# A change to a kernel

A Trainium2 kernel in raw Bass. Each change is traced through the code before it is run; then its result is given, and at the end why.

## The inputs

From the reference program:

~~~python
D_MODEL = 1024
BATCH = 1
SEQ = 256
DEPTH = 2
N_A_LAYERS = DEPTH // 2
N_B_LAYERS = DEPTH - N_A_LAYERS
N_DENSE = (DEPTH + 1) // 2
N_MOE = DEPTH // 2
D_RNN = D_MODEL
N_LRU_BLOCKS = 8
LRU_BW = D_RNN // N_LRU_BLOCKS
CONV_W = 4
LRU_C = 8.0
N_HEADS = 16
HEAD_DIM = 64
D_ATTN = N_HEADS * HEAD_DIM
Q_BLOCK = 128
D_FF = 2816
N_EXPERTS = 8
TOP_K = 2
D_EXP = 3584
EPS = 1e-6
kernel_name = "yoco_rglru_fox_moe_hybrid"
_drawn_inputs = setup_inputs
def setup_inputs(seed: int = 0) -> dict:
    key = jax.random.key(seed)
    ks = jax.random.split(key, 24)
    f32 = jnp.float32
    def nrm(k, shape, fan_in):
        return jax.random.normal(k, shape, f32) * (fan_in ** -0.5)
    x = jax.random.normal(ks[0], (BATCH, SEQ, D_MODEL), f32)
    norm_g = 1.0 + 0.02 * jax.random.normal(ks[1], (DEPTH, 2, D_MODEL), f32)
    lru_w_in = nrm(ks[2], (N_A_LAYERS, D_MODEL, 2 * D_RNN), D_MODEL)
    lru_conv_w = nrm(ks[3], (N_A_LAYERS, CONV_W, D_RNN), CONV_W)
    lru_conv_b = 0.02 * jax.random.normal(ks[4], (N_A_LAYERS, D_RNN), f32)
    lru_gate_w = nrm(ks[5], (N_A_LAYERS, 2, N_LRU_BLOCKS, LRU_BW, LRU_BW), LRU_BW)
    lru_gate_b = 0.1 * jax.random.normal(ks[6], (N_A_LAYERS, 2, D_RNN), f32)
    u = jax.random.uniform(ks[7], (N_A_LAYERS, D_RNN), f32, minval=0.9, maxval=0.999)
    s = u ** (1.0 / LRU_C)
    lru_lambda = jnp.log(s) - jnp.log1p(-s)
    lru_w_out = nrm(ks[8], (N_A_LAYERS, D_RNN, D_MODEL), D_RNN)
    kv_norm_g = 1.0 + 0.02 * jax.random.normal(ks[9], (D_MODEL,), f32)
    w_kvf = nrm(ks[10], (D_MODEL, 2 * D_ATTN + N_HEADS), D_MODEL)
    b_f = 3.0 + 0.5 * jax.random.normal(ks[11], (N_HEADS,), f32)
    fox_w_qg = nrm(ks[12], (N_B_LAYERS, D_MODEL, 2 * D_ATTN), D_MODEL)
    fox_w_o = nrm(ks[13], (N_B_LAYERS, D_ATTN, D_MODEL), D_ATTN)
    mlp_w_gu = nrm(ks[14], (N_DENSE, D_MODEL, 2 * D_FF), D_MODEL)
    mlp_w_down = nrm(ks[15], (N_DENSE, D_FF, D_MODEL), D_FF)
    moe_router = nrm(ks[16], (N_MOE, D_MODEL, N_EXPERTS), D_MODEL)
    moe_w_gu = nrm(ks[17], (N_MOE, N_EXPERTS, D_MODEL, 2 * D_EXP), D_MODEL)
    moe_w_down = nrm(ks[18], (N_MOE, N_EXPERTS, D_EXP, D_MODEL), D_EXP)
    final_norm_g = 1.0 + 0.02 * jax.random.normal(ks[19], (D_MODEL,), f32)
    return {"x": x, "norm_g": norm_g, "lru_w_in": lru_w_in, "lru_conv_w": lru_conv_w,
            "lru_conv_b": lru_conv_b, "lru_gate_w": lru_gate_w, "lru_gate_b": lru_gate_b,
            "lru_lambda": lru_lambda, "lru_w_out": lru_w_out, "kv_norm_g": kv_norm_g,
            "w_kvf": w_kvf, "b_f": b_f, "fox_w_qg": fox_w_qg, "fox_w_o": fox_w_o,
            "mlp_w_gu": mlp_w_gu, "mlp_w_down": mlp_w_down, "moe_router": moe_router,
            "moe_w_gu": moe_w_gu, "moe_w_down": moe_w_down, "final_norm_g": final_norm_g}
def setup_inputs(seed=0):
    import zlib
    import numpy as np
    out = dict(_drawn_inputs(seed))
    spreads = {}
    factors = {'kv_norm_g': 3.728, 'final_norm_g': 2.83}
    for name, (base, spread) in spreads.items():
        noise = np.random.default_rng([zlib.crc32(name.encode()), seed]).standard_normal(out[name].shape)
        drawn = base * np.exp(spread * noise) if base else spread * noise
        out[name] = __import__('jax').numpy.asarray(drawn.astype(out[name].dtype))
    for name, factor in factors.items():
        out[name] = (out[name] * factor).astype(out[name].dtype)
    return out
~~~

## The kernel

This version passes the check below. Parts that the changes do not touch are left out, as marked.

~~~python
from contextlib import ExitStack
import concourse.bass as bass
from concourse import mybir
P = 128
D = 1024
T = 256
NT = T // P
KD = D // P
NHEADS = 16
HD = D // NHEADS
D_FF = 2816
D_EXP = 3584
NE = 8
EPS = 1e-6
LRU_C = 8.0
CONV_W = 4
NEG = -1e30
UW = 2048
RAW = 6
SPL = 3
HALF = D // 2
U_XB, U_GB, U_OUT = 0, 4, 8
PAIRS = D_FF // (2 * P)
U_FF = 12
U_K = U_FF + 3 * PAIRS
U_V, U_Q, U_G, U_O = U_K + 4, U_K + 8, U_K + 12, U_K + 16
U_MOE = U_O + 4
CH = D_EXP // 512
JU = 6 * CH
J6 = JU // RAW
R_NORM, R_KVN, R_CB, R_CW, R_GB, R_LAM, R_END = 0, 32, 40, 48, 80, 96, 104
SLOT_COLS = 2 * NE + 1
def yoco_kernel(nc, x_in, norm_g, lru_w_in, lru_conv_w, lru_conv_b, lru_gate_w, lru_gate_b, lru_lambda,
                lru_w_out, kv_norm_g, w_kvf, b_f, fox_w_qg, fox_w_o, mlp_w_gu, mlp_w_down,
                moe_router, moe_w_gu, moe_w_down, final_norm_g, cf_dram, out):
    f32, f32r, bf16, i32 = mybir.dt.float32, mybir.dt.float32r, mybir.dt.bfloat16, mybir.dt.int32
    ALU, ACT, AX = mybir.AluOpType, mybir.ActivationFunctionType, mybir.AxisListType
    ctx = ExitStack()
    with ctx:
        def sb(name, shape, dt=f32, into=ctx):
            return into.enter_context(nc.sbuf_tensor(name, shape, dt))
        def sem(name):
            return ctx.enter_context(nc.semaphore(name))
# ... lines 44 to 48 left out
        alt_hi = sb("alt_hi", [P, KD, T], f32r)
        alt_lo = sb("alt_lo", [P, KD, T], f32r)
        x = sb("x", [P, NT, D])
        xs = sb("xs", [P, NT, D])
        ident = sb("ident", [P, P])
        ident_bf = sb("ident_bf", [P, P], bf16)
        ones = sb("ones", [P, P])
        upto = sb("upto", [P, P])
        before = sb("before", [P, P])
        maskf = sb("maskf", [P, P])
        mask_bf = sb("mask_bf", [P, P], bf16)
        iota = sb("iota", [P, P])
        rows = sb("rows", [P, P])
        cols = sb("cols", [P, R_END])
        wf_raw = sb("wf_raw", [P, KD, NHEADS])
        wf_hi = sb("wf_hi", [P, KD, NHEADS], f32r)
        wf_lo = sb("wf_lo", [P, KD, NHEADS], f32r)
        rt_raw = sb("rt_raw", [P, KD, NE])
        rt_hi = sb("rt_hi", [P, KD, NE], f32r)
        rt_lo = sb("rt_lo", [P, KD, NE], f32r)
        bf_bc = sb("bf_bc", [P, NHEADS])
        ss = sb("ss", [P, 5, NT])
        msq = sb("msq", [P, 5, NT])
        rstd = sb("rstd", [P, 5, NT])
        neghalf = sb("neghalf", [P, NT])
        lam_s = sb("lam_s", [P, 8, KD])
        m4ls = sb("m4ls", [P, KD])
        f_s = sb("f_s", [P, 9, NT * NHEADS])
        c_t = sb("c_t", [P, NT, NHEADS])
        c_T = sb("c_T", [NHEADS, T])
        negmax = sb("negmax", [P, 2, NT])
        psums = sb("psums", [P, 2, NT])
        pinv = sb("pinv", [P, 2, NT])
        route = sb("route", [P, 12, NT, NE])
        top8 = sb("top8", [P, NT, 8])
        rcol = sb("rcol", [P, 8, NT])
# ... lines 85 to 97 left out
        with ExitStack() as att:
            k_T = sb("k_T", [P, KD, T], f32, att)
            q_T = sb("q_T", [P, KD, T], f32, att)
            v_sb = sb("v_sb", [P, NT, D], f32, att)
            c_bc = sb("c_bc", [P, NHEADS, T], f32, att)
            prob = sb("prob", [P, 2, 3 * P], f32, att)
            prob_T = sb("prob_T", [P, 2, 3 * P], f32, att)
        tg = th
        with ExitStack() as ffn:
# ... lines 107 to 116 left out
        bank = [ctx.enter_context(nc.psum_tensor(f"bank{i}", [P, 512], f32)) for i in range(8)]
        raw_full = [sem(f"raw_full{i}") for i in range(RAW)]
        hi_done, lo_done, unit_used = sem("hi_done"), sem("lo_done"), sem("unit_used")
        x_loaded, rows_loaded, bcast_loaded, gatew_loaded = (sem(n) for n in ("x_loaded", "rows_loaded", "bcast_loaded", "gatew_loaded"))
        smallw_loaded, cf_stored, cbc_loaded, gfin_loaded, stored = (sem(n) for n in ("smallw_loaded", "cf_stored", "cbc_loaded", "gfin_loaded", "stored"))
        blank, consts, consts_v = sem("blank"), sem("consts"), sem("consts_v")
        rows_T, cols_ready = sem("rows_T"), sem("cols_ready")
        small_hi, small_lo = sem("small_hi"), sem("small_lo")
# ... lines 125 to 129 left out
        sig_done, tanh_done, bx_done, sqrt_done, gelu_done = (sem(n) for n in ("sig_done", "tanh_done", "bx_done", "sqrt_done", "gelu_done"))
        yl_ready, alt_hi_done, alt_lo_done, x_added = (sem(n) for n in ("yl_ready", "alt_hi_done", "alt_lo_done", "x_added"))
        silu_done, h_done, hid_hi_done, hid_lo_done = (sem(n) for n in ("silu_done", "h_done", "hid_hi_done", "hid_lo_done"))
        f_done, f_abs, f_exp, logf_ready, cf_done, cT_ready = (sem(n) for n in ("f_done", "f_abs", "f_exp", "logf_ready", "cf_done", "cT_ready"))
        k_ready, v_ready, q_ready, tg_ready = (sem(n) for n in ("k_ready", "v_ready", "q_ready", "tg_ready"))
        s_done, s_ready, p_exp, p_norm, pt_done, pt_ready, pv_done, o_ready = (sem(n) for n in ("s_done", "s_ready", "p_exp", "p_norm", "pt_done", "pt_ready", "pv_done", "o_ready"))
        logits_done, v1_ready, e_ready, mask_ready, rank_done, njobs_ready = (sem(n) for n in ("logits_done", "v1_ready", "e_ready", "mask_ready", "rank_done", "njobs_ready"))
# ... lines 137 to 141 left out
        def cols256(w, c):
            return w.rearrange("(k p) n -> p k n", p=P)[:, :, bass.ds(c * 256, 256)]
# ... lines 144 to 156 left out
        def _(sp):
            def load(u, n, width, src):
                if not (isinstance(n, int) and u + RAW * n < RAW):
                    sp.wait_ge(lo_done, units(u, n) - RAW + 1)
                dst = raw[:, u % RAW, :].rearrange("p (k n) -> p k n", n=width)
                sp.dma_start(dst, src).then_inc(raw_full[u % RAW], 16)
            for c in range(8):
                load(U_XB + c, 0, 256, cols256(w_in, c))
            for c in range(4):
                load(U_OUT + c, 0, HALF, square(w_out, c // 2, c % 2))
# ... lines 167 to 211 left out
        @block.gpsimd
        def _(pool):
            g = nc.gpsimd
            for row, src in ((R_NORM, norm_g.rearrange("l s (c p) -> (l s c) p", p=P)),
                             (R_KVN, kv_norm_g.rearrange("(c p) -> c p", p=P)),
                             (R_CB, lru_conv_b[0].rearrange("(c p) -> c p", p=P)),
                             (R_CW, lru_conv_w[0].rearrange("w (c p) -> (w c) p", p=P)),
                             (R_GB, lru_gate_b[0].rearrange("g (c p) -> (g c) p", p=P)),
                             (R_LAM, lru_lambda[0].rearrange("(c p) -> c p", p=P))):
                pool.dma_start(rows[row:row + src.shape[0], :], src).then_inc(rows_loaded, 16)
            g.memset(ident[:], 0.0).then_inc(blank, 1)
            g.memset(ones[:], 1.0).then_inc(blank, 1)
            g.memset(maskf[:], 0.0).then_inc(blank, 1)
# ... lines 225 to 228 left out
            pool.wait_ge(blank, 4)
            g.affine_select(out=ident[:], in_=ident[:], compare_op=ALU.not_equal, fill=1.0, base=0,
                            pattern=[[-1, P]], channel_multiplier=1).then_inc(consts, 1)
            g.affine_select(out=upto[:], in_=ones[:], compare_op=ALU.is_ge, fill=0.0, base=0,
                            pattern=[[1, P]], channel_multiplier=-1).then_inc(consts, 1)
            g.affine_select(out=before[:], in_=ones[:], compare_op=ALU.is_ge, fill=0.0, base=-1,
                            pattern=[[1, P]], channel_multiplier=-1).then_inc(consts, 1)
            g.affine_select(out=maskf[:], in_=maskf[:], compare_op=ALU.is_ge, fill=NEG, base=0,
                            pattern=[[-1, P]], channel_multiplier=1).then_inc(consts, 1)
            def norm_scale(n):
                pool.wait_ge(sq_act, n + 1)
                pool.wait_ge(sq_dve, n + 1)
                g.tensor_scalar(msq[:, n, :], ss[:, n, :], 1.0 / D, EPS, ALU.mult, ALU.add).then_inc(msq_ready, 1)
                pool.wait_ge(msq_ready, n + 1)
                g.tensor_tensor(rstd[:, n, :], msq[:, n, :], neghalf[:], ALU.pow).then_inc(rstd_ready, 1)
# ... lines 244 to 247 left out
                g.tensor_tensor(part, i_sb[:, j % 2, :, :], part, ALU.mult).then_inc(bx_done, 1)
            norm_scale(1)
            norm_scale(2)
            pool.wait_ge(cT_ready, 2)
            pool.dma_start(cf_dram, c_T[:]).then_inc(cf_stored, 16)
            pool.wait_ge(cf_stored, 16)
            pool.dma_start(c_bc[:].rearrange("p h t -> p (h t)"),
                           cf_dram.rearrange("h t -> (h t)").partition_broadcast(P)).then_inc(cbc_loaded, 16)
            norm_scale(3)
            pool.dma_start(gfin_bc[:], final_norm_g.partition_broadcast(P)).then_inc(gfin_loaded, 16)
            norm_scale(4)
        @block.scalar
        def _(act):
            a = nc.scalar
            act.dma_start(x[:, 0, :], x_in[0, 0:P, :]).then_inc(x_loaded, 16)
            act.dma_start(x[:, 1, :], x_in[0, P:T, :]).then_inc(x_loaded, 16)
            act.dma_start(gate_w[:, :, :], lru_gate_w[0].rearrange("g n d e -> d (g n) e")).then_inc(gatew_loaded, 16)
            act.dma_start(wf_raw[:], w_kvf.rearrange("(k p) n -> p k n", p=P)[:, :, 2 * D:]).then_inc(smallw_loaded, 16)
            act.dma_start(rt_raw[:], moe_router[0].rearrange("(k p) n -> p k n", p=P)).then_inc(smallw_loaded, 16)
            act.dma_start(bf_bc[:], b_f.partition_broadcast(P)).then_inc(bcast_loaded, 16)
            def split_hi(u, n=0):
                act.wait_ge(raw_full[u % RAW], raw_count(u, n))
                if not (isinstance(n, int) and u + RAW * n < SPL):
                    act.wait_ge(unit_used, units(u, n) - SPL + 1)
                a.activation(w_hi[:, u % SPL, :], raw[:, u % RAW, :], ACT.Copy).then_inc(hi_done, 1)
# ... lines 273 to 356 left out
            act.wait_ge(f_abs, 1)
            a.activation(f_s[:, 2, :], f_s[:, 1, :], ACT.Exp, scale=-1.0).then_inc(f_exp, 1)
            split_hi(U_K + SPL)
            for k in range(1, 16):
                if 1 <= k <= 4:
                    act.wait_ge(unit_used, U_K + k)
                    a.activation(k_T[:, 2 * k - 2:2 * k, :], bank[4 + (k - 1) % 2][:].rearrange("p (c n) -> p c n", c=2),
# ... lines 364 to 372 left out
                                 ACT.Copy, scale=HD ** -0.5).then_inc(q_ready, 1)
                if k < 12:
                    split_hi(U_K + k + SPL)
            for i in range(NHEADS + 3):
                if i < NHEADS:
                    act.wait_ge(s_ready, i + 1)
                    for t in range(NT):
                        part = prob[:, i % 2, 0:P] if t == 0 else prob[:, i % 2, P:3 * P]
                        a.activation(part, part, ACT.Exp, bias=negmax[:, i % 2, t:t + 1],
                                     accum_out=psums[:, i % 2, t:t + 1]).then_inc(p_exp, 1)
                if 1 <= i <= NHEADS:
                    act.wait_ge(pt_done, i)
                    if i >= 3:
                        act.wait_ge(pv_done, i - 2)
                    a.activation(prob_T[:, (i - 1) % 2, :], bank[2 + (i - 1) % 2][:, 0:3 * P], ACT.Copy).then_inc(pt_ready, 1)
                if i % 4 == 2 and i // 4 < 4:
                    c = i // 4
                    act.wait_ge(unit_used, U_G + c + 1)
                    a.activation(tg[:, 2 * c:2 * c + 2, :], bank[6 + c % 2][:].rearrange("p (c n) -> p c n", c=2),
                                 ACT.Tanh, scale=0.5).then_inc(tg_ready, 1)
                    split_hi(U_G + c + SPL)
                if i >= 4 and i % 2 == 0:
                    hp = (i - 4) // 2
                    act.wait_ge(o_ready, hp + 1)
                    a.activation(alt_hi[:, hp, :], q_T[:, hp, :], ACT.Copy, scale=0.5).then_inc(alt_hi_done, 1)
            for k in range(4):
# ... lines 399 to 443 left out
        def _(dve):
            v = nc.vector
            chain = [0]
            def link(ins):
                chain[0] += 1
                ins.then_inc(link_v, 1)
                dve.wait_ge(link_v, chain[0])
            def split_lo(u, n=0):
                dve.wait_ge(hi_done, units(u, n) + 1)
                v.tensor_tensor(w_lo[:, u % SPL, :], raw[:, u % RAW, :], w_hi[:, u % SPL, :].bitcast(f32),
                                ALU.subtract).then_inc(lo_done, 1)
# ... lines 455 to 461 left out
            def norm_lo(i, gain, hi, lo):
                for c in range(KD):
                    if c % 2 == 0:
                        dve.wait_ge(act_hi_done, KD * i + c + 2)
                    v.scalar_tensor_tensor(out=lo[:, c, :], in0=bank[c // 2][:, (c % 2) * T:(c % 2 + 1) * T],
                                           scalar=cols[:, gain + c:gain + c + 1], in1=hi[:, c, :].bitcast(f32),
                                           op0=ALU.mult, op1=ALU.subtract).then_inc(act_lo_done, 1)
            def log1p_terms(s, z_min, out_scale, out):
                link(v.tensor_scalar(s(3), s(2), 2.0, None, ALU.add))
                link(v.reciprocal(s(4), s(3)))
                link(v.tensor_tensor(s(3), s(2), s(4), ALU.mult))
                link(v.tensor_tensor(s(4), s(3), s(3), ALU.mult))
                link(v.tensor_scalar(s(5), s(4), 1.0 / 15, None, ALU.mult))
                for n in (13, 11, 9, 7, 5, 3):
                    link(v.scalar_tensor_tensor(out=s(5), in0=s(5), scalar=1.0 / n, in1=s(4), op0=ALU.add, op1=ALU.mult))
                link(v.scalar_tensor_tensor(out=s(5), in0=s(5), scalar=1.0, in1=s(3), op0=ALU.add, op1=ALU.mult))
                link(v.scalar_tensor_tensor(out=s(5), in0=s(5), scalar=-2.0, in1=z_min, op0=ALU.mult, op1=ALU.add))
                return v.tensor_scalar(out, s(5), out_scale, None, ALU.mult)
# ... lines 480 to 486 left out
            dve.wait_ge(consts, 5)
            v.tensor_copy(ident_bf[:], ident[:]).then_inc(consts_v, 1)
            v.tensor_copy(mask_bf[:], maskf[:]).then_inc(consts_v, 1)
            dve.wait_ge(rows_T, 1)
            link(v.tensor_copy(cols[:], bank[7][:, 0:R_END]))
            lam = cols[:, R_LAM:R_LAM + KD]
            v.scalar_tensor_tensor(out=lam_s[:, 0, :], in0=lam, scalar=-1.0, in1=lam, op0=ALU.mult,
# ... lines 494 to 578 left out
            scale_x(2)
            norm_lo(2, R_KVN, alt_hi, alt_lo)
            norm_lo(3, R_NORM + 2 * KD, act_hi, act_lo)
            dve.wait_ge(f_done, 1)
            dve.wait_ge(bcast_loaded, 16)
            for t in range(NT):
                link(v.tensor_tensor(f_s[:, 0, t * NHEADS:(t + 1) * NHEADS], bank[6][:, t * NHEADS:(t + 1) * NHEADS], bf_bc[:], ALU.add))
            v.scalar_tensor_tensor(out=f_s[:, 1, :], in0=f_s[:, 0, :], scalar=-1.0, in1=f_s[:, 0, :], op0=ALU.mult,
                                   op1=ALU.max).then_inc(f_abs, 1)
            link(v.tensor_scalar(f_s[:, 6, :], f_s[:, 0, :], 0.0, None, ALU.min))
            dve.wait_ge(f_exp, 1)
            log1p_terms(lambda n: f_s[:, n, :], f_s[:, 6, :], 1.0, f_s[:, 7, :]).then_inc(logf_ready, 1)
            split_lo(U_K + SPL)
            split_lo(U_K + 1 + SPL)
            dve.wait_ge(cf_done, 1)
            v.tensor_copy(c_t[:].rearrange("p t h -> p (t h)"), bank[7][:, 0:NT * NHEADS]).then_inc(cT_ready, 1)
            v.tensor_copy(c_T[:], bank[7][0:NHEADS, 64:64 + T]).then_inc(cT_ready, 1)
            for k in range(2, 12):
                split_lo(U_K + k + SPL)
            dve.wait_ge(cT_ready, 2)
            dve.wait_ge(cbc_loaded, 16)
            for i in range(NHEADS + 3):
                if i < NHEADS:
                    dve.wait_ge(s_done, i + 1)
                    if i >= 2:
                        dve.wait_ge(pt_done, i - 1)
                    for t in range(NT):
                        cut = slice(0, P) if t == 0 else slice(P, 3 * P)
                        link(v.scalar_tensor_tensor(out=prob[:, i % 2, cut], in0=bank[i % 2][:, cut], scalar=c_t[:, t, i:i + 1],
                                                    in1=c_bc[:, i, 0:P * (t + 1)], op0=ALU.add, op1=ALU.subtract))
                        last = v.tensor_reduce(negmax[:, i % 2, t:t + 1], prob[:, i % 2, cut], AX.X, ALU.max, negate=True)
                    last.then_inc(s_ready, 1)
                if 1 <= i <= NHEADS:
                    b = (i - 1) % 2
                    dve.wait_ge(p_exp, 2 * i)
                    link(v.reciprocal(pinv[:, b, :], psums[:, b, :]))
                    v.tensor_scalar(prob[:, b, 0:P], prob[:, b, 0:P], pinv[:, b, 0:1], None, ALU.mult)
                    v.tensor_scalar(prob[:, b, P:3 * P], prob[:, b, P:3 * P], pinv[:, b, 1:2], None, ALU.mult).then_inc(p_norm, 1)
                if i % 4 == 2 and i // 4 < 4:
                    split_lo(U_G + i // 4 + SPL)
                if i >= 3 and i % 2 == 1:
                    hp = (i - 3) // 2
                    dve.wait_ge(pv_done, 2 * hp + 2)
                    dve.wait_ge(tg_ready, hp // 2 + 1)
                    v.scalar_tensor_tensor(out=q_T[:, hp, :], in0=tg[:, hp, :], scalar=1.0, in1=bank[4 + hp % 2][:, 0:T],
                                           op0=ALU.add, op1=ALU.mult).then_inc(o_ready, 1)
                if i >= 4 and i % 2 == 0:
                    hp = (i - 4) // 2
                    dve.wait_ge(alt_hi_done, 2 + hp + 1)
                    v.scalar_tensor_tensor(out=alt_lo[:, hp, :], in0=q_T[:, hp, :], scalar=0.5, in1=alt_hi[:, hp, :].bitcast(f32),
                                           op0=ALU.mult, op1=ALU.subtract).then_inc(alt_lo_done, 1)
# ... lines 630 to 643 left out
            LOG, GT, EQ, INC, MASK, EXP, GATE, OFF = range(8)
# ... lines 645 to 746 left out
        def _(pe):
            t_ = nc.tensor
            def mm3(dst, l_hi, l_lo, r_hi, r_lo, start, stop):
                t_.matmul(dst, l_lo, r_hi, start=start, stop=False)
                t_.matmul(dst, l_hi, r_lo, start=False, stop=False)
                return t_.matmul(dst, l_hi, r_hi, start=False, stop=stop)
            def unit_ready(u, n=0):
                pe.wait_ge(lo_done, units(u, n) + 1)
            def stationary_unit(u, n, a_hi, a_lo, dst, first_count=None):
                unit_ready(u, n)
                for f in range(2):
                    for k in range(KD):
                        if first_count is not None and f == 0:
                            pe.wait_ge(act_lo_done, first_count + k + 1)
                        w = slice(k * 256 + f * P, k * 256 + f * P + P)
                        last = mm3(dst[:, f * T:(f + 1) * T], w_hi[:, u % SPL, w], w_lo[:, u % SPL, w],
                                   a_hi[:, k, :], a_lo[:, k, :], k == 0, k == KD - 1)
                last.then_inc(unit_used, 1)
# ... lines 765 to 842 left out
            transpose_x(2)
            pe.wait_ge(small_lo, 2)
            pe.wait_ge(act_lo_done, 3 * KD)
            for t in range(NT):
                for k in range(KD):
                    last = mm3(bank[6][:, t * NHEADS:(t + 1) * NHEADS], alt_hi[:, k, t * P:(t + 1) * P], alt_lo[:, k, t * P:(t + 1) * P],
                               wf_hi[:, k, :], wf_lo[:, k, :], k == 0, k == KD - 1)
            last.then_inc(f_done, 1)
            for c in range(4):
                if c >= 2:
                    pe.wait_ge(k_ready, c - 1)
                stationary_unit(U_K + c, 0, alt_hi, alt_lo, bank[4 + c % 2])
                if c == 1:
                    pe.wait_ge(logf_ready, 1)
                    lf = [f_s[:, 7, t * NHEADS:(t + 1) * NHEADS] for t in range(NT)]
                    t_.matmul(bank[7][:, 0:NHEADS], upto[:], lf[0], start=True, stop=True)
                    t_.matmul(bank[7][:, NHEADS:2 * NHEADS], ones[:], lf[0], start=True, stop=False)
                    t_.matmul(bank[7][:, NHEADS:2 * NHEADS], upto[:], lf[1], start=False, stop=True)
                    t_.matmul(bank[7][0:NHEADS, 64:64 + P], lf[0], upto[:], start=True, stop=True)
                    t_.matmul(bank[7][0:NHEADS, 64 + P:64 + T], lf[0], ones[:], start=True, stop=False)
                    t_.matmul(bank[7][0:NHEADS, 64 + P:64 + T], lf[1], upto[:], start=False, stop=True).then_inc(cf_done, 1)
            pe.wait_ge(act_lo_done, 4 * KD)
            for c in range(4):
                moving_unit(U_V + c, alt_hi, alt_lo, c % 2, [bank[2 * (c // 2)], bank[2 * (c // 2) + 1]])
            for c in range(4):
                pe.wait_ge(k_ready if c < 2 else q_ready, 3 + c if c < 2 else c - 1)
                stationary_unit(U_Q + c, 0, act_hi, act_lo, bank[4 + c % 2])
            pe.wait_ge(v_ready, 4)
            pe.wait_ge(consts_v, 2)
            pe.wait_ge(cT_ready, 2)
            for i in range(NHEADS + 2):
                if i < NHEADS:
                    rows_h = slice(HD * (i % 2), HD * (i % 2) + HD)
                    hp = i // 2
                    if i % 4 == 0:
                        pe.wait_ge(q_ready, i // 4 + 1)
                    if i >= 2:
                        pe.wait_ge(s_ready, i - 1)
                    s0, s1 = bank[i % 2][:, 0:P], bank[i % 2][:, P:3 * P]
                    t_.matmul(s0, ident_bf[:], mask_bf[:], start=True, stop=False)
                    t_.matmul(s0, q_T[rows_h, hp, 0:P], k_T[rows_h, hp, 0:P], start=False, stop=True)
                    t_.matmul(s1, q_T[rows_h, hp, P:T], k_T[rows_h, hp, 0:T], start=True, stop=False)
                    t_.matmul(bank[i % 2][:, 2 * P:3 * P], ident_bf[:], mask_bf[:], start=False, stop=True).then_inc(s_done, 1)
                if i % 4 == 1 and i // 4 < 4:
                    c = i // 4
                    if c >= 2:
                        pe.wait_ge(tg_ready, c - 1)
                    stationary_unit(U_G + c, 0, act_hi, act_lo, bank[6 + c % 2])
                if 1 <= i <= NHEADS:
                    h = i - 1
                    pe.wait_ge(p_norm, h + 1)
                    if h >= 2:
                        pe.wait_ge(pt_ready, h - 1)
                    for n in range(3):
                        last = t_.transpose(bank[2 + h % 2][:, n * P:(n + 1) * P], prob[:, h % 2, n * P:(n + 1) * P], ident[:])
                    last.then_inc(pt_done, 1)
                if i >= 2:
                    h = i - 2
                    hp = h // 2
                    pe.wait_ge(pt_ready, h + 1)
                    if h % 2 == 0 and hp >= 2:
# ... lines 904 to 918 left out
            pe.wait_ge(mask_ready, 2)
            m0, m1 = route[:, 4, 0, :], route[:, 4, 1, :]
            t_.matmul(bank[5][:, 0:NE], before[:], m0, start=True, stop=True)
            t_.matmul(bank[5][:, NE:2 * NE], ones[:], m0, start=True, stop=False)
            t_.matmul(bank[5][:, NE:2 * NE], before[:], m1, start=False, stop=True)
            t_.matmul(bank[5][:, 2 * NE:3 * NE], ones[:], m0, start=True, stop=False)
            t_.matmul(bank[5][:, 2 * NE:3 * NE], ones[:], m1, start=False, stop=True).then_inc(rank_done, 1)
            src_hi = alt_hi[:].rearrange("p c n -> p (c n)")
            src_lo = alt_lo[:].rearrange("p c n -> p (c n)")
            def gather():
# ... lines 929 to 1006 left out
_INS = ["x", "norm_g", "lru_w_in", "lru_conv_w", "lru_conv_b", "lru_gate_w", "lru_gate_b", "lru_lambda", "lru_w_out",
        "kv_norm_g", "w_kvf", "b_f", "fox_w_qg", "fox_w_o", "mlp_w_gu", "mlp_w_down", "moe_router", "moe_w_gu",
        "moe_w_down", "final_norm_g"]
def kernel(**inputs):
# ... lines 1011 to 1014 left out
    arrays, args = {}, []
    for name in _INS:
        a = _np.ascontiguousarray(inputs[name])
        arrays[f"in_{name}"] = a
        args.append(nc.dram_tensor(f"in_{name}", a.shape, mybir.dt.from_np(a.dtype), kind="ExternalInput").ap())
    cf = nc.dram_tensor("cf_dram", (NHEADS, T), mybir.dt.float32).ap()
    out = nc.dram_tensor("out_0", (1, T, D), mybir.dt.float32, kind="ExternalOutput").ap()
    yoco_kernel(nc, *args, cf, out)
    r = _run(nc, [arrays], core_ids=[0])
    return r.results[0]["out_0"]
~~~

## The check

Each version is built for the chip and then run in the instruction-level simulator with its race detector on. The run must end, and the outputs must be finite and agree with the reference within bounds. A version can fail by a data race, a semaphore race, a deadlock, NaN or inf, wrong values, a read of memory that it has not written, or a refusal by the build. The simulator fills memory that was never written with NaN and refuses most reads of bytes that still belong to an earlier tile. The race detector takes semaphore waits and drains, with what follows from them, as order. Queue order serves between TensorE's matmuls and transposes, except in the row-tile case below; on another engine it does not order a compute instruction's write after an earlier compute instruction's read, whatever the distance. It also counts as data races, when nothing orders them, two engines on one PSUM bank and 32-partition quadrant, reads included; two matmuls from different row tiles of one tiling mode into one bank and quadrant; and two Pool instructions in which different Q7 cores both read or both write the same 16 partitions, the cores being counted from each operand's start partition. A wait on an engine's compute instruction covers its earlier compute instructions. Most reads of SBUF or PSUM bytes last written under another tensor's name are refused, padding included.

## Change 1, to the kernel above

~~~diff
--- before.py
+++ after.py
@@ -19,6 +19,7 @@
 RAW = 6
 SPL = 3
 HALF = D // 2
+PS = 3
 U_XB, U_GB, U_OUT = 0, 4, 8
 PAIRS = D_FF // (2 * P)
 U_FF = 12
@@ -29,10 +30,11 @@
 JU = 6 * CH
 J6 = JU // RAW
 R_NORM, R_KVN, R_CB, R_CW, R_GB, R_LAM, R_END = 0, 32, 40, 48, 80, 96, 104
+CR = 32 + NHEADS
 SLOT_COLS = 2 * NE + 1
 def yoco_kernel(nc, x_in, norm_g, lru_w_in, lru_conv_w, lru_conv_b, lru_gate_w, lru_gate_b, lru_lambda,
                 lru_w_out, kv_norm_g, w_kvf, b_f, fox_w_qg, fox_w_o, mlp_w_gu, mlp_w_down,
-                moe_router, moe_w_gu, moe_w_down, final_norm_g, cf_dram, out):
+                moe_router, moe_w_gu, moe_w_down, final_norm_g, out):
     f32, f32r, bf16, i32 = mybir.dt.float32, mybir.dt.float32r, mybir.dt.bfloat16, mybir.dt.int32
     ALU, ACT, AX = mybir.AluOpType, mybir.ActivationFunctionType, mybir.AxisListType
     ctx = ExitStack()
@@ -52,7 +54,7 @@
         xs = sb("xs", [P, NT, D])
         ident = sb("ident", [P, P])
         ident_bf = sb("ident_bf", [P, P], bf16)
-        ones = sb("ones", [P, P])
+        ones = sb("ones", [P, T])
         upto = sb("upto", [P, P])
         before = sb("before", [P, P])
         maskf = sb("maskf", [P, P])
@@ -66,19 +68,17 @@
         rt_raw = sb("rt_raw", [P, KD, NE])
         rt_hi = sb("rt_hi", [P, KD, NE], f32r)
         rt_lo = sb("rt_lo", [P, KD, NE], f32r)
-        bf_bc = sb("bf_bc", [P, NHEADS])
+        bf_col = sb("bf_col", [NHEADS, 1])
+        head_1 = sb("head_1", [CR, NHEADS], f32r)
         ss = sb("ss", [P, 5, NT])
         msq = sb("msq", [P, 5, NT])
         rstd = sb("rstd", [P, 5, NT])
         neghalf = sb("neghalf", [P, NT])
         lam_s = sb("lam_s", [P, 8, KD])
         m4ls = sb("m4ls", [P, KD])
-        f_s = sb("f_s", [P, 9, NT * NHEADS])
-        c_t = sb("c_t", [P, NT, NHEADS])
-        c_T = sb("c_T", [NHEADS, T])
-        negmax = sb("negmax", [P, 2, NT])
-        psums = sb("psums", [P, 2, NT])
-        pinv = sb("pinv", [P, 2, NT])
+        negmax = sb("negmax", [P, PS, NT])
+        psums = sb("psums", [P, PS, NT])
+        pinv = sb("pinv", [P, PS, NT])
         route = sb("route", [P, 12, NT, NE])
         top8 = sb("top8", [P, NT, 8])
         rcol = sb("rcol", [P, 8, NT])
@@ -99,8 +99,10 @@
             k_T = sb("k_T", [P, KD, T], f32, att)
             q_T = sb("q_T", [P, KD, T], f32, att)
             v_sb = sb("v_sb", [P, NT, D], f32, att)
-            c_bc = sb("c_bc", [P, NHEADS, T], f32, att)
-            prob = sb("prob", [P, 2, 3 * P], f32, att)
+            f_s = sb("f_s", [NHEADS, 8, T], f32, att)
+            c_pos = sb("c_pos", [CR, T], f32r, att)
+            c_neg = sb("c_neg", [CR, T], f32r, att)
+            prob = sb("prob", [P, PS, 3 * P], f32, att)
             prob_T = sb("prob_T", [P, 2, 3 * P], f32, att)
         tg = th
         with ExitStack() as ffn:
@@ -117,8 +119,8 @@
         bank = [ctx.enter_context(nc.psum_tensor(f"bank{i}", [P, 512], f32)) for i in range(8)]
         raw_full = [sem(f"raw_full{i}") for i in range(RAW)]
         hi_done, lo_done, unit_used = sem("hi_done"), sem("lo_done"), sem("unit_used")
-        x_loaded, rows_loaded, bcast_loaded, gatew_loaded = (sem(n) for n in ("x_loaded", "rows_loaded", "bcast_loaded", "gatew_loaded"))
-        smallw_loaded, cf_stored, cbc_loaded, gfin_loaded, stored = (sem(n) for n in ("smallw_loaded", "cf_stored", "cbc_loaded", "gfin_loaded", "stored"))
+        x_loaded, rows_loaded, bf_loaded, gatew_loaded = (sem(n) for n in ("x_loaded", "rows_loaded", "bf_loaded", "gatew_loaded"))
+        smallw_loaded, gfin_loaded, stored = (sem(n) for n in ("smallw_loaded", "gfin_loaded", "stored"))
         blank, consts, consts_v = sem("blank"), sem("consts"), sem("consts_v")
         rows_T, cols_ready = sem("rows_T"), sem("cols_ready")
         small_hi, small_lo = sem("small_hi"), sem("small_lo")
@@ -130,7 +132,7 @@
         sig_done, tanh_done, bx_done, sqrt_done, gelu_done = (sem(n) for n in ("sig_done", "tanh_done", "bx_done", "sqrt_done", "gelu_done"))
         yl_ready, alt_hi_done, alt_lo_done, x_added = (sem(n) for n in ("yl_ready", "alt_hi_done", "alt_lo_done", "x_added"))
         silu_done, h_done, hid_hi_done, hid_lo_done = (sem(n) for n in ("silu_done", "h_done", "hid_hi_done", "hid_lo_done"))
-        f_done, f_abs, f_exp, logf_ready, cf_done, cT_ready = (sem(n) for n in ("f_done", "f_abs", "f_exp", "logf_ready", "cf_done", "cT_ready"))
+        f_done, f_abs, f_exp, c_blank, c_ready, c_hi_done, c_lo_done = (sem(n) for n in ("f_done", "f_abs", "f_exp", "c_blank", "c_ready", "c_hi_done", "c_lo_done"))
         k_ready, v_ready, q_ready, tg_ready = (sem(n) for n in ("k_ready", "v_ready", "q_ready", "tg_ready"))
         s_done, s_ready, p_exp, p_norm, pt_done, pt_ready, pv_done, o_ready = (sem(n) for n in ("s_done", "s_ready", "p_exp", "p_norm", "pt_done", "pt_ready", "pv_done", "o_ready"))
         logits_done, v1_ready, e_ready, mask_ready, rank_done, njobs_ready = (sem(n) for n in ("logits_done", "v1_ready", "e_ready", "mask_ready", "rank_done", "njobs_ready"))
@@ -160,6 +162,8 @@
                     sp.wait_ge(lo_done, units(u, n) - RAW + 1)
                 dst = raw[:, u % RAW, :].rearrange("p (k n) -> p k n", n=width)
                 sp.dma_start(dst, src).then_inc(raw_full[u % RAW], 16)
+            for t in range(NT):
+                sp.dma_start(x[:, t, :], x_in[0, t * P:(t + 1) * P, :]).then_inc(x_loaded, 16)
             for c in range(8):
                 load(U_XB + c, 0, 256, cols256(w_in, c))
             for c in range(4):
@@ -212,13 +216,6 @@
         @block.gpsimd
         def _(pool):
             g = nc.gpsimd
-            for row, src in ((R_NORM, norm_g.rearrange("l s (c p) -> (l s c) p", p=P)),
-                             (R_KVN, kv_norm_g.rearrange("(c p) -> c p", p=P)),
-                             (R_CB, lru_conv_b[0].rearrange("(c p) -> c p", p=P)),
-                             (R_CW, lru_conv_w[0].rearrange("w (c p) -> (w c) p", p=P)),
-                             (R_GB, lru_gate_b[0].rearrange("g (c p) -> (g c) p", p=P)),
-                             (R_LAM, lru_lambda[0].rearrange("(c p) -> c p", p=P))):
-                pool.dma_start(rows[row:row + src.shape[0], :], src).then_inc(rows_loaded, 16)
             g.memset(ident[:], 0.0).then_inc(blank, 1)
             g.memset(ones[:], 1.0).then_inc(blank, 1)
             g.memset(maskf[:], 0.0).then_inc(blank, 1)
@@ -229,9 +226,9 @@
             pool.wait_ge(blank, 4)
             g.affine_select(out=ident[:], in_=ident[:], compare_op=ALU.not_equal, fill=1.0, base=0,
                             pattern=[[-1, P]], channel_multiplier=1).then_inc(consts, 1)
-            g.affine_select(out=upto[:], in_=ones[:], compare_op=ALU.is_ge, fill=0.0, base=0,
+            g.affine_select(out=upto[:], in_=ones[:, 0:P], compare_op=ALU.is_ge, fill=0.0, base=0,
                             pattern=[[1, P]], channel_multiplier=-1).then_inc(consts, 1)
-            g.affine_select(out=before[:], in_=ones[:], compare_op=ALU.is_ge, fill=0.0, base=-1,
+            g.affine_select(out=before[:], in_=ones[:, 0:P], compare_op=ALU.is_ge, fill=0.0, base=-1,
                             pattern=[[1, P]], channel_multiplier=-1).then_inc(consts, 1)
             g.affine_select(out=maskf[:], in_=maskf[:], compare_op=ALU.is_ge, fill=NEG, base=0,
                             pattern=[[-1, P]], channel_multiplier=1).then_inc(consts, 1)
@@ -248,23 +245,23 @@
                 g.tensor_tensor(part, i_sb[:, j % 2, :, :], part, ALU.mult).then_inc(bx_done, 1)
             norm_scale(1)
             norm_scale(2)
-            pool.wait_ge(cT_ready, 2)
-            pool.dma_start(cf_dram, c_T[:]).then_inc(cf_stored, 16)
-            pool.wait_ge(cf_stored, 16)
-            pool.dma_start(c_bc[:].rearrange("p h t -> p (h t)"),
-                           cf_dram.rearrange("h t -> (h t)").partition_broadcast(P)).then_inc(cbc_loaded, 16)
             norm_scale(3)
             pool.dma_start(gfin_bc[:], final_norm_g.partition_broadcast(P)).then_inc(gfin_loaded, 16)
             norm_scale(4)
         @block.scalar
         def _(act):
             a = nc.scalar
-            act.dma_start(x[:, 0, :], x_in[0, 0:P, :]).then_inc(x_loaded, 16)
-            act.dma_start(x[:, 1, :], x_in[0, P:T, :]).then_inc(x_loaded, 16)
+            for row, src in ((R_NORM, norm_g.rearrange("l s (c p) -> (l s c) p", p=P)),
+                             (R_KVN, kv_norm_g.rearrange("(c p) -> c p", p=P)),
+                             (R_CB, lru_conv_b[0].rearrange("(c p) -> c p", p=P)),
+                             (R_CW, lru_conv_w[0].rearrange("w (c p) -> (w c) p", p=P)),
+                             (R_GB, lru_gate_b[0].rearrange("g (c p) -> (g c) p", p=P)),
+                             (R_LAM, lru_lambda[0].rearrange("(c p) -> c p", p=P))):
+                act.dma_start(rows[row:row + src.shape[0], :], src).then_inc(rows_loaded, 16)
             act.dma_start(gate_w[:, :, :], lru_gate_w[0].rearrange("g n d e -> d (g n) e")).then_inc(gatew_loaded, 16)
             act.dma_start(wf_raw[:], w_kvf.rearrange("(k p) n -> p k n", p=P)[:, :, 2 * D:]).then_inc(smallw_loaded, 16)
             act.dma_start(rt_raw[:], moe_router[0].rearrange("(k p) n -> p k n", p=P)).then_inc(smallw_loaded, 16)
-            act.dma_start(bf_bc[:], b_f.partition_broadcast(P)).then_inc(bcast_loaded, 16)
+            act.dma_start(bf_col[:], b_f.rearrange("(h o) -> h o", o=1)).then_inc(bf_loaded, 16)
             def split_hi(u, n=0):
                 act.wait_ge(raw_full[u % RAW], raw_count(u, n))
                 if not (isinstance(n, int) and u + RAW * n < SPL):
@@ -357,7 +354,12 @@
             act.wait_ge(f_abs, 1)
             a.activation(f_s[:, 2, :], f_s[:, 1, :], ACT.Exp, scale=-1.0).then_inc(f_exp, 1)
             split_hi(U_K + SPL)
-            for k in range(1, 16):
+            for k in range(1, 13):
+                if k == 3:
+                    act.wait_ge(c_ready, 1)
+                    act.wait_ge(c_blank, 2)
+                    a.activation(c_pos[0:NHEADS, :], f_s[:, 0, :], ACT.Copy).then_inc(c_hi_done, 1)
+                    a.activation(c_neg[0:NHEADS, :], f_s[:, 0, :], ACT.Copy, scale=-1.0).then_inc(c_hi_done, 1)
                 if 1 <= k <= 4:
                     act.wait_ge(unit_used, U_K + k)
                     a.activation(k_T[:, 2 * k - 2:2 * k, :], bank[4 + (k - 1) % 2][:].rearrange("p (c n) -> p c n", c=2),
@@ -373,26 +375,28 @@
                                  ACT.Copy, scale=HD ** -0.5).then_inc(q_ready, 1)
                 if k < 12:
                     split_hi(U_K + k + SPL)
-            for i in range(NHEADS + 3):
+            for i in range(NHEADS + 5):
                 if i < NHEADS:
                     act.wait_ge(s_ready, i + 1)
-                    for t in range(NT):
-                        part = prob[:, i % 2, 0:P] if t == 0 else prob[:, i % 2, P:3 * P]
-                        a.activation(part, part, ACT.Exp, bias=negmax[:, i % 2, t:t + 1],
-                                     accum_out=psums[:, i % 2, t:t + 1]).then_inc(p_exp, 1)
-                if 1 <= i <= NHEADS:
-                    act.wait_ge(pt_done, i)
-                    if i >= 3:
-                        act.wait_ge(pv_done, i - 2)
-                    a.activation(prob_T[:, (i - 1) % 2, :], bank[2 + (i - 1) % 2][:, 0:3 * P], ACT.Copy).then_inc(pt_ready, 1)
+                    if i >= PS:
+                        act.wait_ge(pt_done, i - PS + 1)
+                    for t, cut in enumerate((slice(0, P), slice(P, 3 * P))):
+                        a.activation(prob[:, i % PS, cut], bank[i % 2][:, cut], ACT.Exp, bias=negmax[:, i % PS, t:t + 1],
+                                     accum_out=psums[:, i % PS, t:t + 1]).then_inc(p_exp, 1)
+                if 2 <= i <= NHEADS + 1:
+                    h = i - 2
+                    act.wait_ge(pt_done, h + 1)
+                    if h >= 2:
+                        act.wait_ge(pv_done, h - 1)
+                    a.activation(prob_T[:, h % 2, :], bank[2 + h % 2][:, 0:3 * P], ACT.Copy).then_inc(pt_ready, 1)
                 if i % 4 == 2 and i // 4 < 4:
                     c = i // 4
                     act.wait_ge(unit_used, U_G + c + 1)
                     a.activation(tg[:, 2 * c:2 * c + 2, :], bank[6 + c % 2][:].rearrange("p (c n) -> p c n", c=2),
                                  ACT.Tanh, scale=0.5).then_inc(tg_ready, 1)
                     split_hi(U_G + c + SPL)
-                if i >= 4 and i % 2 == 0:
-                    hp = (i - 4) // 2
+                if i >= 6 and i % 2 == 0:
+                    hp = (i - 6) // 2
                     act.wait_ge(o_ready, hp + 1)
                     a.activation(alt_hi[:, hp, :], q_T[:, hp, :], ACT.Copy, scale=0.5).then_inc(alt_hi_done, 1)
             for k in range(4):
@@ -487,6 +491,9 @@
             dve.wait_ge(consts, 5)
             v.tensor_copy(ident_bf[:], ident[:]).then_inc(consts_v, 1)
             v.tensor_copy(mask_bf[:], maskf[:]).then_inc(consts_v, 1)
+            link(v.memset(head_1[:].bitcast(i32), 0))
+            for row in (0, 32):
+                v.tensor_copy(head_1[row:row + NHEADS, :], ident[row:row + NHEADS, row:row + NHEADS]).then_inc(consts_v, 1)
             dve.wait_ge(rows_T, 1)
             link(v.tensor_copy(cols[:], bank[7][:, 0:R_END]))
             lam = cols[:, R_LAM:R_LAM + KD]
@@ -579,51 +586,46 @@
             scale_x(2)
             norm_lo(2, R_KVN, alt_hi, alt_lo)
             norm_lo(3, R_NORM + 2 * KD, act_hi, act_lo)
+            v.memset(c_pos[:].bitcast(i32), 0).then_inc(c_blank, 1)
+            v.memset(c_neg[:].bitcast(i32), 0).then_inc(c_blank, 1)
             dve.wait_ge(f_done, 1)
-            dve.wait_ge(bcast_loaded, 16)
-            for t in range(NT):
-                link(v.tensor_tensor(f_s[:, 0, t * NHEADS:(t + 1) * NHEADS], bank[6][:, t * NHEADS:(t + 1) * NHEADS], bf_bc[:], ALU.add))
+            dve.wait_ge(bf_loaded, 16)
+            link(v.tensor_scalar(f_s[:, 0, :], bank[6][0:NHEADS, 0:T], bf_col[:, 0:1], None, ALU.add))
             v.scalar_tensor_tensor(out=f_s[:, 1, :], in0=f_s[:, 0, :], scalar=-1.0, in1=f_s[:, 0, :], op0=ALU.mult,
                                    op1=ALU.max).then_inc(f_abs, 1)
             link(v.tensor_scalar(f_s[:, 6, :], f_s[:, 0, :], 0.0, None, ALU.min))
+            split_lo(U_K + SPL)
             dve.wait_ge(f_exp, 1)
-            log1p_terms(lambda n: f_s[:, n, :], f_s[:, 6, :], 1.0, f_s[:, 7, :]).then_inc(logf_ready, 1)
-            split_lo(U_K + SPL)
-            split_lo(U_K + 1 + SPL)
-            dve.wait_ge(cf_done, 1)
-            v.tensor_copy(c_t[:].rearrange("p t h -> p (t h)"), bank[7][:, 0:NT * NHEADS]).then_inc(cT_ready, 1)
-            v.tensor_copy(c_T[:], bank[7][0:NHEADS, 64:64 + T]).then_inc(cT_ready, 1)
-            for k in range(2, 12):
+            link(log1p_terms(lambda n: f_s[:, n, :], f_s[:, 6, :], 1.0, f_s[:, 7, :]))
+            v.tensor_tensor_scan(f_s[:, 0, :], ones[0:NHEADS, :], f_s[:, 7, :], 0.0, ALU.mult, ALU.add).then_inc(c_ready, 1)
+            for k in range(1, 12):
+                if k == 3:
+                    dve.wait_ge(c_hi_done, 2)
+                    v.tensor_tensor(c_pos[32:CR, :], f_s[:, 0, :], c_pos[0:NHEADS, :].bitcast(f32), ALU.subtract).then_inc(c_lo_done, 1)
+                    v.tensor_tensor(c_neg[32:CR, :], c_pos[0:NHEADS, :].bitcast(f32), f_s[:, 0, :], ALU.subtract).then_inc(c_lo_done, 1)
                 split_lo(U_K + k + SPL)
-            dve.wait_ge(cT_ready, 2)
-            dve.wait_ge(cbc_loaded, 16)
-            for i in range(NHEADS + 3):
+            for i in range(NHEADS + 5):
                 if i < NHEADS:
                     dve.wait_ge(s_done, i + 1)
-                    if i >= 2:
-                        dve.wait_ge(pt_done, i - 1)
-                    for t in range(NT):
-                        cut = slice(0, P) if t == 0 else slice(P, 3 * P)
-                        link(v.scalar_tensor_tensor(out=prob[:, i % 2, cut], in0=bank[i % 2][:, cut], scalar=c_t[:, t, i:i + 1],
-                                                    in1=c_bc[:, i, 0:P * (t + 1)], op0=ALU.add, op1=ALU.subtract))
-                        last = v.tensor_reduce(negmax[:, i % 2, t:t + 1], prob[:, i % 2, cut], AX.X, ALU.max, negate=True)
+                    for t, cut in enumerate((slice(0, P), slice(P, 3 * P))):
+                        last = v.tensor_reduce(negmax[:, i % PS, t:t + 1], bank[i % 2][:, cut], AX.X, ALU.max, negate=True)
                     last.then_inc(s_ready, 1)
                 if 1 <= i <= NHEADS:
-                    b = (i - 1) % 2
+                    b = (i - 1) % PS
                     dve.wait_ge(p_exp, 2 * i)
                     link(v.reciprocal(pinv[:, b, :], psums[:, b, :]))
                     v.tensor_scalar(prob[:, b, 0:P], prob[:, b, 0:P], pinv[:, b, 0:1], None, ALU.mult)
                     v.tensor_scalar(prob[:, b, P:3 * P], prob[:, b, P:3 * P], pinv[:, b, 1:2], None, ALU.mult).then_inc(p_norm, 1)
                 if i % 4 == 2 and i // 4 < 4:
                     split_lo(U_G + i // 4 + SPL)
-                if i >= 3 and i % 2 == 1:
-                    hp = (i - 3) // 2
+                if i >= 5 and i % 2 == 1:
+                    hp = (i - 5) // 2
                     dve.wait_ge(pv_done, 2 * hp + 2)
                     dve.wait_ge(tg_ready, hp // 2 + 1)
                     v.scalar_tensor_tensor(out=q_T[:, hp, :], in0=tg[:, hp, :], scalar=1.0, in1=bank[4 + hp % 2][:, 0:T],
                                            op0=ALU.add, op1=ALU.mult).then_inc(o_ready, 1)
-                if i >= 4 and i % 2 == 0:
-                    hp = (i - 4) // 2
+                if i >= 6 and i % 2 == 0:
+                    hp = (i - 6) // 2
                     dve.wait_ge(alt_hi_done, 2 + hp + 1)
                     v.scalar_tensor_tensor(out=alt_lo[:, hp, :], in0=q_T[:, hp, :], scalar=0.5, in1=alt_hi[:, hp, :].bitcast(f32),
                                            op0=ALU.mult, op1=ALU.subtract).then_inc(alt_lo_done, 1)
@@ -843,24 +845,13 @@
             transpose_x(2)
             pe.wait_ge(small_lo, 2)
             pe.wait_ge(act_lo_done, 3 * KD)
-            for t in range(NT):
-                for k in range(KD):
-                    last = mm3(bank[6][:, t * NHEADS:(t + 1) * NHEADS], alt_hi[:, k, t * P:(t + 1) * P], alt_lo[:, k, t * P:(t + 1) * P],
-                               wf_hi[:, k, :], wf_lo[:, k, :], k == 0, k == KD - 1)
+            for k in range(KD):
+                last = mm3(bank[6][0:NHEADS, 0:T], wf_hi[:, k, :], wf_lo[:, k, :], alt_hi[:, k, :], alt_lo[:, k, :], k == 0, k == KD - 1)
             last.then_inc(f_done, 1)
             for c in range(4):
                 if c >= 2:
                     pe.wait_ge(k_ready, c - 1)
                 stationary_unit(U_K + c, 0, alt_hi, alt_lo, bank[4 + c % 2])
-                if c == 1:
-                    pe.wait_ge(logf_ready, 1)
-                    lf = [f_s[:, 7, t * NHEADS:(t + 1) * NHEADS] for t in range(NT)]
-                    t_.matmul(bank[7][:, 0:NHEADS], upto[:], lf[0], start=True, stop=True)
-                    t_.matmul(bank[7][:, NHEADS:2 * NHEADS], ones[:], lf[0], start=True, stop=False)
-                    t_.matmul(bank[7][:, NHEADS:2 * NHEADS], upto[:], lf[1], start=False, stop=True)
-                    t_.matmul(bank[7][0:NHEADS, 64:64 + P], lf[0], upto[:], start=True, stop=True)
-                    t_.matmul(bank[7][0:NHEADS, 64 + P:64 + T], lf[0], ones[:], start=True, stop=False)
-                    t_.matmul(bank[7][0:NHEADS, 64 + P:64 + T], lf[1], upto[:], start=False, stop=True).then_inc(cf_done, 1)
             pe.wait_ge(act_lo_done, 4 * KD)
             for c in range(4):
                 moving_unit(U_V + c, alt_hi, alt_lo, c % 2, [bank[2 * (c // 2)], bank[2 * (c // 2) + 1]])
@@ -868,36 +859,40 @@
                 pe.wait_ge(k_ready if c < 2 else q_ready, 3 + c if c < 2 else c - 1)
                 stationary_unit(U_Q + c, 0, act_hi, act_lo, bank[4 + c % 2])
             pe.wait_ge(v_ready, 4)
-            pe.wait_ge(consts_v, 2)
-            pe.wait_ge(cT_ready, 2)
-            for i in range(NHEADS + 2):
+            pe.wait_ge(consts_v, 4)
+            pe.wait_ge(c_lo_done, 2)
+            for i in range(NHEADS + 3):
                 if i < NHEADS:
                     rows_h = slice(HD * (i % 2), HD * (i % 2) + HD)
                     hp = i // 2
                     if i % 4 == 0:
                         pe.wait_ge(q_ready, i // 4 + 1)
                     if i >= 2:
-                        pe.wait_ge(s_ready, i - 1)
-                    s0, s1 = bank[i % 2][:, 0:P], bank[i % 2][:, P:3 * P]
-                    t_.matmul(s0, ident_bf[:], mask_bf[:], start=True, stop=False)
-                    t_.matmul(s0, q_T[rows_h, hp, 0:P], k_T[rows_h, hp, 0:P], start=False, stop=True)
-                    t_.matmul(s1, q_T[rows_h, hp, P:T], k_T[rows_h, hp, 0:T], start=True, stop=False)
-                    t_.matmul(bank[i % 2][:, 2 * P:3 * P], ident_bf[:], mask_bf[:], start=False, stop=True).then_inc(s_done, 1)
+                        pe.wait_ge(p_exp, 2 * (i - 2) + 2)
+                    for t in range(NT):
+                        keys, queries = slice(0, P * (t + 1)), slice(P * t, P * (t + 1))
+                        dst = bank[i % 2][:, P * t:P * t + P * (t + 1)]
+                        head = head_1[:, i:i + 1]
+                        t_.matmul(dst, c_pos[:, queries], head.to_broadcast([CR, P * (t + 1)]), start=True, stop=False)
+                        t_.matmul(dst, head.to_broadcast([CR, P]), c_neg[:, keys], start=False, stop=False)
+                        t_.matmul(bank[i % 2][:, 2 * P * t:2 * P * t + P], ident_bf[:], mask_bf[:], start=False, stop=False)
+                        last = t_.matmul(dst, q_T[rows_h, hp, queries], k_T[rows_h, hp, keys], start=False, stop=True)
+                    last.then_inc(s_done, 1)
                 if i % 4 == 1 and i // 4 < 4:
                     c = i // 4
                     if c >= 2:
                         pe.wait_ge(tg_ready, c - 1)
                     stationary_unit(U_G + c, 0, act_hi, act_lo, bank[6 + c % 2])
-                if 1 <= i <= NHEADS:
-                    h = i - 1
+                if 2 <= i <= NHEADS + 1:
+                    h = i - 2
                     pe.wait_ge(p_norm, h + 1)
                     if h >= 2:
                         pe.wait_ge(pt_ready, h - 1)
                     for n in range(3):
-                        last = t_.transpose(bank[2 + h % 2][:, n * P:(n + 1) * P], prob[:, h % 2, n * P:(n + 1) * P], ident[:])
+                        last = t_.transpose(bank[2 + h % 2][:, n * P:(n + 1) * P], prob[:, h % PS, n * P:(n + 1) * P], ident[:])
                     last.then_inc(pt_done, 1)
-                if i >= 2:
-                    h = i - 2
+                if i >= 3:
+                    h = i - 3
                     hp = h // 2
                     pe.wait_ge(pt_ready, h + 1)
                     if h % 2 == 0 and hp >= 2:
@@ -919,10 +914,10 @@
             pe.wait_ge(mask_ready, 2)
             m0, m1 = route[:, 4, 0, :], route[:, 4, 1, :]
             t_.matmul(bank[5][:, 0:NE], before[:], m0, start=True, stop=True)
-            t_.matmul(bank[5][:, NE:2 * NE], ones[:], m0, start=True, stop=False)
+            t_.matmul(bank[5][:, NE:2 * NE], ones[:, 0:P], m0, start=True, stop=False)
             t_.matmul(bank[5][:, NE:2 * NE], before[:], m1, start=False, stop=True)
-            t_.matmul(bank[5][:, 2 * NE:3 * NE], ones[:], m0, start=True, stop=False)
-            t_.matmul(bank[5][:, 2 * NE:3 * NE], ones[:], m1, start=False, stop=True).then_inc(rank_done, 1)
+            t_.matmul(bank[5][:, 2 * NE:3 * NE], ones[:, 0:P], m0, start=True, stop=False)
+            t_.matmul(bank[5][:, 2 * NE:3 * NE], ones[:, 0:P], m1, start=False, stop=True).then_inc(rank_done, 1)
             src_hi = alt_hi[:].rearrange("p c n -> p (c n)")
             src_lo = alt_lo[:].rearrange("p c n -> p (c n)")
             def gather():
@@ -1017,8 +1012,7 @@
         a = _np.ascontiguousarray(inputs[name])
         arrays[f"in_{name}"] = a
         args.append(nc.dram_tensor(f"in_{name}", a.shape, mybir.dt.from_np(a.dtype), kind="ExternalInput").ap())
-    cf = nc.dram_tensor("cf_dram", (NHEADS, T), mybir.dt.float32).ap()
     out = nc.dram_tensor("out_0", (1, T, D), mybir.dt.float32, kind="ExternalOutput").ap()
-    yoco_kernel(nc, *args, cf, out)
+    yoco_kernel(nc, *args, out)
     r = _run(nc, [arrays], core_ids=[0])
     return r.results[0]["out_0"]
~~~

### Trace

1. Hunks, in order.
 - `PS = 3`, `CR = 48`; `cf_dram` and its DMA pair go.
 - `ones` becomes [128,256]; `upto`, `before` and the rank matmuls slice `[:, 0:P]`.
 - `bf_col` [16,1] and `head_1` [48,16] f32r are new. `f_s` becomes [16,8,256] inside `att`. `c_pos`, `c_neg` [48,256] f32r are new. `c_t`, `c_T`, `c_bc` go. `negmax`, `psums`, `pinv`, `prob` get 3 slots.
 - Semaphores `c_blank`, `c_ready`, `c_hi_done`, `c_lo_done`, `bf_loaded` are new.
 - The x loads move to SP and the row loads to ACT.
 - ACT: c split at k == 3, loop to 13; exp now reads the bank; the `prob_T` copy lags by one more.
 - DVE: `head_1`, blanking, forget gate in [head, time], scan, low parts, max straight from PSUM.
 - PE: forget logits as [16,256] in bank 6; cumulative matmuls in bank 7 go; scores gain c_pos and c_neg matmuls; transposes and PV lag by one more.

2. Constants. `head_1` is zeroed under `link`, then rows 0..15 and 32..47 each receive a 16x16 identity from `ident[row:row+16, row:row+16]`. Rows 16..31 keep zero. `consts_v` gains 2 increments, giving 4, and PE waits for 4. The ident source is covered by `dve.wait_ge(consts, 5)`. The bytes are all written under their own name.

3. Gate chain. PE writes bank 6 partitions 0..15, 256 columns (1 KiB, one bank). DVE adds `bf_col` after `bf_loaded` 16, one DMA. Slot 1 is raised by `f_abs`; ACT writes slot 2; `log1p_terms` uses slots 2..5, 6 and 7, so 8 slots suffice. The scan computes 1*state + logf, a running sum over 256 positions. It overwrites slot 0: are earlier readers finished? The last reader is the linked min, and that wait covers the `f_abs` instruction before it. Closed.

4. Split. ACT waits `c_ready` 1 and `c_blank` 2, writes c_pos[0:16] = hi and c_neg[0:16] = -hi. DVE waits `c_hi_done` 2, then writes rows 32..47: c-hi and hi-c. Both inputs start at partition 0, so the two-quadrant input hazard does not arise; the output starts at 32. Rows 16..31 hold zero from the memset. PE waits `c_lo_done` 2.

5. Does the k == 3 exchange deadlock? DVE runs `split_lo(U_K + SPL)` before `f_exp`, and ACT issues that hi part after `f_exp`'s activation. DVE then scans, raising `c_ready` without further input. ACT k=1 needs `unit_used` U_K+1 and, for unit U_K+4, U_K+2; PE can do both from units already split. ACT k=2 needs U_K+3, for which PE c=2 waits `k_ready` 1, from ACT k=1. DVE k=1,2 follow ACT k=1,2. ACT k=3 then finds `c_ready`. No cycle appears. Some lines of this loop are left out; the trimmed trips 13..15 carry no `split_hi`, since that needs k < 12.

6. Three-slot rotation. At i=0..2 ACT has no slot wait. At i=3 it waits `pt_done` 1, so head 0's transposes have read slot 0; these followed `p_norm` 1, so psums slot 0 was read too. PE at i=2 transposes head 0 after scores with `p_exp` >= 2, available. At i=9 ACT waits `pt_done` 7, raised by PE at i=8 for head 6. DVE's negmax slot at i follows `p_exp` 2(i-1), which includes head i-3. Bank i%2 is rewritten by PE only after `p_exp` 2(i-1), so head i-2's exps have read it, and their `s_ready` wait puts DVE's reads before. The tail: o_ready hp 7 at DVE i=19, ACT at i=20, loops end at 20. These waits balance.

7. Score algebra. For t=0, dst is columns 0:128; for t=1, 128:384. c_pos with the head column gives c[query], and the head column with c_neg gives -c[key]. The mask goes to columns 0:128 and 256:384, the diagonal blocks. `start=True` at t=1 clears the bank's bits, but t=0's group is then finished, so its data remain. Values look right.

8. Which rows of the array do these matmuls use? c_pos and head_1 have 48 partitions from 0, which needs a 64-row tile at row 0. The q·k matmul uses `rows_h = slice(HD * (i % 2), ...)`: row 0 for even i, row 64 for odd i, also 64 rows. All have 128 output partitions, hence one tiling mode. Before the change, bank i%2 met only one 64-row position: bank 0 row 0, bank 1 row 64, beside the full-array mask.

9. Run i=0: every 64-row matmul into bank 0 is at row 0; queue order serves. Run i=1, bank 1. Order at t=0: c_pos (row 0), c_neg (row 0), mask (128 rows), q·k (row 64, columns 0:128). Next, t=1: c_pos (row 0, columns 128:384), immediately after the row-64 matmul. Both write bank 1 on all 128 partitions. Does anything stand between? No wait or other matmul lies between the `last = t_.matmul(...)` of t=0 and `t_.matmul(dst, c_pos[:, queries], ...)` of t=1; `s_done` is raised only after t=1. The Trainium skill's PSUM page says two TensorE writes from different row tiles of one mode into one bank and quadrant collide, and disjoint columns do not help. Queue order is expressly insufficient here. The pair recurs at i=3, 5, ... 15.

10. Could the mask separate the others? Between c_neg and q·k it does stand, with 128 rows; that does not affect the bare pair in step 9.

11. Other places: ones[:, 0:P] slices keep old shapes; row loads on ACT still make 6 increments; x loads 2. The f_s move into `att` overlays earlier scopes whose lines are left out; no guess is made.

12. Weighing: the dependencies and values close, while at head 1 two adjacent matmuls from row tiles 0 and 64 write bank 1 with no order between them. It depends only on program text, so it occurs on every schedule. The remaining doubt is how a 48-row operand is tiled; 64 rows is the natural size. The forecast is a data race on a PSUM bank.

Verdict before the run: it fails with a data race (chance of passing: 13 in 100).

### Result

The version failed with a data race.

~~~text
PsumBankConflict: PSUM bank conflict (core 0): PE WRITE(bank1) and the earlier PE WRITE(bank1) both use PSUM bank 1, partitions 0-31, and nothing orders them: the earlier instruction is PE instruction #2379 and engine PE is only synchronized with PE instructions through #2273. PSUM collision: two Tensor Engine matmuls from different row tiles (stationary operands at SBUF partitions 0 and 64, tiling mode 64x128) write the same PSUM bank quadrant (partitions 0-127 and 0-127) without ordering. The PE array runs different row tiles of one tiling mode concurrently; on trn2 this is NRT error 1004 (PSUM_COLLISION) at 4 or more fp32 columns per matmul and silently wrong sums at 1-2 columns.
Prior Instruction I-4795 :  PE Matmult out=[dt.float32@bank1_set:[[512, 128], [1, 128]]] in=[dt.float32r@c_neg_set:[[256, 48], [1, 128]], dt.float32r@head_1_set+1:[[16, 48], [0, 128]]] start_tensor_calc=False stop_tensor_calc=False tile_size=(64, 128) tile_position=(0, 0) 
Current Instruction I-4797 :  PE Matmult out=[dt.float32@bank1_set:[[512, 128], [1, 128]]] in=[dt.float32@k_T_set+131072:[[2048, 64], [1, 128]], dt.float32@q_T_set+131072:[[2048, 64], [1, 128]]] start_tensor_calc=False stop_tensor_calc=True tile_size=(64, 128) tile_position=(64, 0) 
~~~

## Trying a fix

Steps 8 and 9 found this fault: row tiles 0 and 64 share bank 1. The message catches it at t=0: I-4795 is the 48-row `c_neg` matmul, I-4797 the `q_T`/`k_T` one; the mask matmul between does not count as order for the race detector. Full-height gate operands, zero-padded, leave only one 64-row tile per bank.

~~~diff
--- before.py
+++ after.py
@@ -31,5 +31,5 @@
 J6 = JU // RAW
 R_NORM, R_KVN, R_CB, R_CW, R_GB, R_LAM, R_END = 0, 32, 40, 48, 80, 96, 104
-CR = 32 + NHEADS
+CR = P
 SLOT_COLS = 2 * NE + 1
 def yoco_kernel(nc, x_in, norm_g, lru_w_in, lru_conv_w, lru_conv_b, lru_gate_w, lru_gate_b, lru_lambda,
@@ -602,6 +602,6 @@
                 if k == 3:
                     dve.wait_ge(c_hi_done, 2)
-                    v.tensor_tensor(c_pos[32:CR, :], f_s[:, 0, :], c_pos[0:NHEADS, :].bitcast(f32), ALU.subtract).then_inc(c_lo_done, 1)
-                    v.tensor_tensor(c_neg[32:CR, :], c_pos[0:NHEADS, :].bitcast(f32), f_s[:, 0, :], ALU.subtract).then_inc(c_lo_done, 1)
+                    v.tensor_tensor(c_pos[32:32 + NHEADS, :], f_s[:, 0, :], c_pos[0:NHEADS, :].bitcast(f32), ALU.subtract).then_inc(c_lo_done, 1)
+                    v.tensor_tensor(c_neg[32:32 + NHEADS, :], c_pos[0:NHEADS, :].bitcast(f32), f_s[:, 0, :], ALU.subtract).then_inc(c_lo_done, 1)
                 split_lo(U_K + k + SPL)
             for i in range(NHEADS + 5):
~~~

With `CR = P` the gate matmuls use the full array, as the mask always did beside the 64-row scores. The existing memsets zero the added rows of `head_1`, `c_pos` and `c_neg`, so sums stay unchanged; columns per partition and semaphore counts also stay. The new risk is that rows 48 to 127 of the blanked tensors overlay left-out earlier tensors, and a later fault may have been hidden. Both seem unlikely. Chance of passing: 85 in 100.

The patched version passed the check.

The run confirms that full-height gate operands clear the reported pair and every other printed meeting of row tiles 0 and 64 in bank 1; the patched version was not run on a chip. The patch cures the fault: it adds no wait and keeps all parts of the change. The forecast's doubt about rows 48 to 127 rested on left-out lines, and no fault showed there. No other printed place needs mending.

## Why change 1 failed

Two matmuls from different row tiles of one tiling mode may not write one bank and quadrant unordered, by the Trainium skill's PSUM page; queue order does not serve. Before the change, scores met one 64-row position per bank, beside the full-array mask.

A chip would be harmed too: q·k of t=0 and c_pos of t=1 are adjacent, and the page measures error 1004. Whether the mask parts the reported pair there is not run.

The trace in hindsight. The forecast was right. Steps 8 and 9 decided it.

Step 10 asks whether the mask could part c_neg from q·k and answers only that it stands there. The message names that pair as unordered, so the first conflict is already inside t=0. The pair of step 9 is a further instance of the same fault, but comes later.

The result settles the tile-size doubt of step 12: 48 rows do take a 64-row tile. Steps 5 and 11 left unprinted lines open; the patched version passed with them unchanged.

To carry over. When a matmul with a shorter contraction is added to a PSUM bank, work out its row tile and compare it with every other matmul into that bank and quadrant. Two from different row tiles of one tiling mode need more than queue order between them, even at disjoint columns. A full-array matmul queued between two row tiles did not count as order here.
